# A change to a kernel

A Trainium2 kernel in Tile. Each change is traced through the code before it is run; then its result is given, and at the end why.

## The inputs

From the reference program:

~~~python
D_MODEL = 1024
BATCH = 1
SEQ = 512
DEPTH = 1
DEC_BATCH = 1
DEC_SEQ = 64
PAST_LEN = 1024
CHUNK = 64
D_MIX = D_MODEL
N_HEADS = 8
HEAD_DIM = 64
ATTN_DIM = N_HEADS * HEAD_DIM
IDX_HEADS = 8
IDX_DIM = 64
TOPK_MAX = 256
CONV_DIM = D_MIX - ATTN_DIM
CONV_WIDTH = 31
D_FF = 4 * D_MODEL
Q_BLOCK = CHUNK
EPS = 1e-6
NEG_INF = -1e30
PROJ_SIZES = (ATTN_DIM, ATTN_DIM, ATTN_DIM, IDX_HEADS * IDX_DIM, IDX_DIM, IDX_HEADS, CONV_DIM, CONV_DIM)
PROJ_DIM = int(sum(PROJ_SIZES))
PROJ_SPLITS = tuple(int(v) for v in np.cumsum(PROJ_SIZES)[:-1])
kernel_name = "hybrid_dsa_conformer_stream_step"
_drawn_inputs = setup_inputs
def setup_inputs(seed: int = 0) -> dict:
    key = jax.random.key(seed)
    ks = jax.random.split(key, 24)
    nrm = lambda k, shape, scale: jax.random.normal(k, shape, jnp.float32) * scale
    return {
        "x_prompt": nrm(ks[0], (BATCH, SEQ, D_MODEL), 1.0),
        "x_sample": nrm(ks[1], (DEC_BATCH, DEC_SEQ, D_MODEL), 1.0),
        "c_prompt": nrm(ks[2], (BATCH, D_MODEL), 1.0),
        "c_sample": nrm(ks[3], (DEC_BATCH, D_MODEL), 1.0),
        "cache_k": nrm(ks[4], (DEPTH, DEC_BATCH, PAST_LEN, N_HEADS, HEAD_DIM), 1.0),
        "cache_v": nrm(ks[5], (DEPTH, DEC_BATCH, PAST_LEN, N_HEADS, HEAD_DIM), 1.0),
        "cache_kidx": nrm(ks[6], (DEPTH, DEC_BATCH, PAST_LEN, IDX_DIM), 1.0),
        "state_conv": nrm(ks[7], (DEPTH, DEC_BATCH, CONV_WIDTH - 1, CONV_DIM), 0.5),
        "w_ada": nrm(ks[8], (DEPTH, D_MODEL, 6 * D_MODEL), 0.5 * D_MODEL ** -0.5),
        "b_ada": nrm(ks[9], (DEPTH, 6 * D_MODEL), 0.02),
        "norm1_g": 1.0 + nrm(ks[10], (DEPTH, D_MODEL), 0.02),
        "w_in": nrm(ks[11], (DEPTH, D_MODEL, PROJ_DIM), D_MODEL ** -0.5),
        "conv_w": nrm(ks[12], (DEPTH, CONV_WIDTH, CONV_DIM), CONV_WIDTH ** -0.5),
        "conv_b": nrm(ks[13], (DEPTH, CONV_DIM), 0.02),
        "conv_ln_g": 1.0 + nrm(ks[14], (DEPTH, CONV_DIM), 0.02),
        "conv_ln_b": nrm(ks[15], (DEPTH, CONV_DIM), 0.02),
        "w_out": nrm(ks[16], (DEPTH, D_MIX, D_MODEL), D_MIX ** -0.5),
        "norm2_g": 1.0 + nrm(ks[17], (DEPTH, D_MODEL), 0.02),
        "w_ff1": nrm(ks[18], (DEPTH, D_MODEL, D_FF), D_MODEL ** -0.5),
        "w_ff2": nrm(ks[19], (DEPTH, D_FF, D_MODEL), D_FF ** -0.5),
        "final_g": 1.0 + nrm(ks[20], (D_MODEL,), 0.02),
    }
def setup_inputs(seed=0):
    import zlib
    import numpy as np
    out = dict(_drawn_inputs(seed))
    spreads = {}
    factors = {'cache_k': 3.119,
     'norm1_g': 2.803,
     'conv_b': 8.0,
     'conv_ln_g': 26.945,
     'conv_ln_b': 25.196,
     'norm2_g': 6.245,
     'final_g': 8.379}
    for name, (base, spread) in spreads.items():
        noise = np.random.default_rng([zlib.crc32(name.encode()), seed]).standard_normal(out[name].shape)
        drawn = base * np.exp(spread * noise) if base else spread * noise
        out[name] = __import__('jax').numpy.asarray(drawn.astype(out[name].dtype))
    for name, factor in factors.items():
        out[name] = (out[name] * factor).astype(out[name].dtype)
    return out
~~~

## The kernel

This version passes the check below. Parts that the changes do not touch are left out, as marked.

~~~python
from contextlib import ExitStack
import concourse.bass as bass
import concourse.tile as tile
from concourse import mybir
from concourse._compat import with_exitstack
FT = mybir.dt.float32
FR = mybir.dt.float32r
BF = mybir.dt.bfloat16
I32 = mybir.dt.int32
AF = mybir.ActivationFunctionType
OP = mybir.AluOpType
AX = mybir.AxisListType
D = 1024
NK = 8
SEQ, SAMP = 512, 64
TOK = SEQ + SAMP
HALF = TOK // 2
JS = (slice(0, HALF), slice(HALF, TOK))
LS = (slice(0, 320), slice(320, TOK))
LT = ((0, 128), (128, 128), (256, 64), (320, 128), (448, 128))
SEGS = (((0, HALF, 0),), ((0, SEQ - HALF, 0), (SEQ - HALF, HALF, 1)))
PAST = 1024
KEYS = PAST + SAMP
KH = KEYS // 2
# ... lines 25 to 27 left out
FF = 4096
NP_ = 4
KP = FF // 128 // NP_
# ... lines 31 to 35 left out
UW = HALO + SEQ + HALO + SAMP
CW = UW - HALO
# ... lines 38 to 45 left out
C_Q, C_K, C_V, C_QI, C_KI, C_GA, C_GB = 0, 512, 1024, 1536, 2048, 2120, 2632
WI_SCALE = 0.3535533845424652 * 0.125
SH1, SC1, G1, SH2, SC2, G2 = range(6)
R_B, R_G1, R_G2, R_CB, R_LG, R_LB, R_N = 0, 48, 56, 64, 68, 72, 76
A, B, S = slice(0, 64), slice(64, 128), slice(SEQ, TOK)
def f(ap):
    return ap.bitcast(FT)
def pump(g, n):
    for _ in range(n):
# ... lines 55 to 59 left out
def step_kernel(ctx: ExitStack, tc: tile.TileContext, io):
    nc = tc.nc
    act, dve, pool, pe = nc.scalar, nc.vector, nc.gpsimd, nc.tensor
    def new_pool(stack, name, bufs=1):
        return stack.enter_context(tc.tile_pool(name=name, bufs=bufs, reuse_waits="tile"))
# ... lines 65 to 69 left out
    ps = ctx.enter_context(tc.tile_pool(name="ps", bufs=1, space=bass.MemoryType.PSUM))
    def mt(shape, dt, name, tag="m", bufs=2):
        return med.tile(shape, dt, name=name, tag=tag, bufs=bufs)
    def bank(tag, bufs):
        return ps.tile([128, 512], FT, name="ps_" + tag, tag=tag, bufs=bufs)
# ... lines 75 to 78 left out
    def p_tp():
        return bank("tp", 2)
    def p_av():
        return bank("av", 1)
    def copy_to(eng, out, in_, scale=None):
        if eng is act:
            act.activation(out, in_, AF.Copy, scale=1.0 if scale is None else scale)
        elif eng is pool:
            pool.tensor_scalar(out, in_, 1.0, 1.0, op0=OP.mult, op1=OP.mult)
        elif scale is None:
            eng.tensor_copy(out, in_)
        else:
            eng.tensor_scalar(out, in_, scale, None, op0=OP.mult)
    def sub(eng, out, a, b):
        eng.tensor_tensor(out, a, b, op=OP.subtract)
    x_p, x_s = io["x_prompt"][0], io["x_sample"][0]
    w_ada, w_in, w_out = io["w_ada"][0], io["w_in"][0], io["w_out"][0]
    w_ff1, w_ff2 = io["w_ff1"][0], io["w_ff2"][0]
# ... lines 97 to 102 left out
    for s, ap in enumerate((io["c_prompt"], io["c_sample"])):
# ... lines 104 to 107 left out
    for i in range(5):
        src, n = xtile(i)
        t = stp.tile([128, D], FT, name=f"xtok{i}")
        nc.sync.dma_start(t[:n], src)
        xt.append((t, n))
        for r, ap in parts[2 * i:2 * i + 2]:
            k = ap.shape[1] // 128
            nc.sync.dma_start(rows[r:r + k, :], ap.rearrange("o (n c) -> (o n) c", c=128))
    BLOCKS = ((0, 2), (2, 2), (4, 2), (6, 1), (7, 1))
    def load_block(b):
        f0, nf = BLOCKS[b]
        tiles = []
        for v in range(2):
            for kh in range(2):
                t = stp.tile([128, 4, 256], FT, name="ada", tag="ada", bufs=ADA)[:, :, :128 * nf]
                c0 = 1024 * v + 128 * f0
                nc.sync.dma_start(t, w_ada[512 * kh:512 * kh + 512, c0:c0 + 128 * nf].rearrange("(k p) c -> p k c", p=128))
                tiles.append(t)
        return tiles
    wraw = {}
    def load_w(name, src, r0, c0, n=128):
        raw = wgt.tile([128, NK, 128], FT, name="wraw", tag="wraw", bufs=3)
        nc.sync.dma_start(raw[:, :, :n], src[r0:r0 + 1024, c0:c0 + n].rearrange("(k p) c -> p k c", p=128))
        wraw[name] = (raw, n)
    def split_w(name, hi=None, lo=None, eng=pool):
        raw, n = wraw.pop(name)
        if hi is None:
            hi = wgt.tile([128, NK, 128], FR, name="whi", tag="whi", bufs=2)
            lo = wgt.tile([128, NK, 128], FR, name="wlo", tag="wlo", bufs=2)
        copy_to(act, hi[:, :, :n], raw[:, :, :n])
        sub(eng, lo[:, :, :n], raw[:, :, :n], f(hi[:, :, :n]))
# ... lines 139 to 150 left out
    ada.append(load_block(1))
    load_w("ga0", w_in, 0, C_GA)
    for b in (2, 3, 4):
        ada.append(load_block(b))
# ... lines 155 to 164 left out
    pa = mt([128, 128], FT, "pa")
# ... lines 166 to 172 left out
    cs = cst.tile([128, NK, 32], FT, name="cs")
    pool.memset(cs, 0.0)
    cols = cst.tile([128, 128], FT, name="cols")
    def columns():
        t = p_tp()
# ... lines 178 to 180 left out
        t = p_tp()
# ... lines 182 to 187 left out
    def mod_steps(g, f0, nf, operand):
        w = 128 * nf
        t = p_tp()
# ... lines 191 to 196 left out
        m = mt([128, 512], FT, "modrow", "mr", 1)
        copy_to(act, m[:, :w], t[:, :w])
        yield P["MODL"]
        t = p_tp()
        for c in range(nf):
            pe.matmul(t[:, 4 * c:4 * c + 4], lhsT=m[:, 128 * c:128 * c + 128], rhs=sel, start=True, stop=True)
        r = slice(f0, f0 + nf)
        src = t[:, :4 * nf].rearrange("p (c v s) -> p v s c", v=2, s=2)
        def both(c0):
            return cols[:, None, c0:c0 + nf].to_broadcast([128, 2, nf])
        for v in range(2):
            dve.tensor_tensor(mod[:, 2 * g + v, :, r], src[:, v], both(R_B + 16 * g + 8 * v + f0), op=OP.add)
# ... lines 209 to 212 left out
    hat = stp.tile([128, NK, TOK], FT, name="hat")
    def rms(i):
        t, n = xt[i]
        junk = mt([128, D], BF, "junk")
        r = ssq[:n, i:i + 1]
        act.activation(junk[:n], t[:n], AF.Square, accum_out=r)
# ... lines 219 to 228 left out
            copy_to(act if b else dve, hat[:, 4 * b:4 * b + 4, 128 * i:128 * i + n],
                    p[:, :4 * n].rearrange("p (k c) -> p k c", k=4))
    hT = []
    def modulate(k):
        h = big.tile([128, 2, TOK], FR, name="h", tag="b")
        full = mt([128, TOK], FT, "hfull")
        for s, r in ((0, slice(0, SEQ)), (1, S)):
            a, b = mod[:, SC1, s, k:k + 1], mod[:, SH1, s, k:k + 1]
            act.activation(h[:, 0, r], hat[:, k, r], AF.Identity, scale=a, bias=b)
            dve.tensor_scalar(full[:, r], hat[:, k, r], a, b, op0=OP.mult, op1=OP.add)
        sub(dve, h[:, 1, :], full, f(h[:, 0, :]))
        hT.append(h)
    def mm3(out, w, src, cs_, first, last):
        hi, lo = w
        pe.matmul(out, lhsT=hi, rhs=src[:, 0, cs_], start=first, stop=False)
        pe.matmul(out, lhsT=hi, rhs=src[:, 1, cs_], start=False, stop=False)
        pe.matmul(out, lhsT=lo, rhs=src[:, 0, cs_], start=False, stop=last)
    behind = [None]
    raws, ready, side, flags = [], [], [], set()
    def w_cols(c0):
        return w_in[:, c0:c0 + 128].rearrange("(k p) c -> p k c", p=128)
    def w_rows(hf, mm):
        return w_out[512 * hf:512 * hf + 512, 256 * mm:256 * mm + 256].rearrange("(k p) c -> p k c", p=128)
    def f_rows(src, r0, c0):
        return src[r0:r0 + 1024, c0:c0 + 128].rearrange("(k p) c -> p k c", p=128)
    order = [w_cols(C_QI + 128 * p) for p in range(4)]
    for c in (1, 2, 3):
        order += [w_cols(C_GB + 128 * c), w_cols(C_GA + 128 * c)]
    for p in range(4):
        order += [w_cols(c0 + 128 * p) for c0 in (C_V, C_K, C_Q)]
# ... lines 259 to 271 stand in the diff
        if raws:
            raw = raws.pop(0)
            hi, lo = stay.pop(0)() if len(stay) > len(raws) + len(order) else [
                wgt.tile([128, 1024], FR, name=nm, tag=nm, bufs=2) for nm in ("whi", "wlo")]
            for c in (slice(0, 512), slice(512, 1024)):
                copy_to(act, hi[:, c], raw[:, c])
                behind[0] = (second[0] if c.start else pool).tensor_tensor(lo[:, c], raw[:, c], f(hi[:, c]), op=OP.subtract).ins
            ready.append((hi, lo))
    def take():
        fetch()
        w = ready.pop(0)
        split()
        return w
    def spawn(g, wait=1):
        side.append([wait, g])
    def tick():
        for e in list(side):
            e[0] -= 1
            if e[0] <= 0:
                try:
                    e[0] = next(e[1]) or 1
                except StopIteration:
                    side.remove(e)
    def until(cond):
        while not cond():
            tick()
    def mtile(evac):
        hi, lo = take()
        for j in range(2):
            t = p_acc()
            for k in range(NK):
                c = slice(128 * k, 128 * k + 128)
                mm3(t[:, :HALF], (hi[:, c], lo[:, c]), hT[k], JS[j], k == 0, k == NK - 1)
                tick()
            evac(j, t[:, :HALF], JS[j])
    def evac_stack(dst, scale):
        def go(j, p, cs_):
            copy_to(act, dst[A, 0, cs_], p[A], scale)
            copy_to(act, dst[B, 1, cs_], p[B], scale)
            for o, s, hi in ((dst[B, 0, cs_], A, dst[A, 0, cs_]), (dst[A, 1, cs_], B, dst[B, 1, cs_])):
                if scale is None:
                    sub(dve, o, p[s], f(hi))
# ... lines 314 to 316 left out
    kiw = mt([128, TOK], FT, "kiw")
    kip = big.tile([128, 2, TOK], FR, name="kip", tag="b")
    def evac_ki(j, p, cs_):
# ... lines 320 to 322 left out
        sub(dve, kip[A, 1, cs_], p[A], f(kip[A, 0, cs_]))
        sub(dve, kip[B, 1, cs_], p[A], f(kip[A, 0, cs_]))
    banks = []
    fw = {}
    def first_w(m, eng):
        hl = [stp.tile([128, NK, 128], FR, name=f"fw{m}{z}") for z in range(2)]
# ... lines 329 to 338 left out
    def products(k, *ms):
        h = hT[k]
        for i in ((0, 1), (2,)):
            for m in ms:
                hi, lo, n = fw[m]
                for j in range(2):
                    t = banks[2 * m + j][:n, :HALF]
                    for z in i:
                        w, x = ((hi, 0), (lo, 0), (hi, 1))[z]
                        pe.matmul(t, lhsT=w[:, k, :n], rhs=h[:, x, JS[j]], start=k + z == 0, stop=k == NK - 1 and z == 2)
# ... lines 349 to 352 left out
    def conv_setup():
        t = p_tp()
# ... lines 355 to 358 left out
        for b in range(16):
            for s in range(4):
                pe.matmul(t[32 * s:32 * s + 32, 8 * b:8 * b + 8], lhsT=small[:, 0, 32 * b:32 * b + 32],
                          rhs=ident[:, 32 * s:32 * s + 8], start=True, stop=True, tile_position=(0, 32 * s), skip_group_check=True)
# ... lines 363 to 379 left out
    def step(*todo):
        if not banks:
            banks.extend([p_acc(), p_acc(), p_acc(), p_lg(), p_lg(), p_av()])
        for e in todo:
            if isinstance(e, int):
# ... lines 385 to 399 left out
    fetch()
    fetch()
# ... lines 402 to 405 left out
    split()
    step((5, 1), (5, 2), (6, 0), (7, 0))
    for j in range(2):
        evac_ki(j, banks[j][:, :HALF], JS[j])
# ... lines 410 to 414 left out
    drm = mid.enter_context(tc.tile_pool(name="drm", bufs=1, space=bass.MemoryType.DRAM))
    def dt_(shape, dt, name):
        return mdp.tile(shape, dt, name=name, tag="d", bufs=7)
    def conv_pe(c):
# ... lines 419 to 421 left out
        ud = drm.tile([128, UW + 4], FT, name="ud", tag="ud", bufs=2)
# ... lines 423 to 425 left out
        for h in range(3):
            rps.append(dt_([128, 4, RW], FT, "rep"))
# ... lines 428 to 430 left out
        for h in range(3):
            t = p_av()
            for g in range(8):
                for cg in range(4):
                    pe.matmul(t[32 * cg:32 * cg + 32, :CT], lhsT=wd[:, 8 * cg + g, :], rhs=rps[h][:, cg, 4 * g:4 * g + CT],
                              start=g == 0, stop=g == 7, tile_position=(0, 32 * cg), skip_group_check=True)
# ... lines 437 to 442 left out
    def glu_evac(c):
        u[c] = mdp.tile([128, UW + 4], FT, name="u", tag="u", bufs=4)
# ... lines 445 to 448 left out
        sig = mt([128, TOK], FT, "sig", "m", 2)
        def evac_gb(j, p, cs_):
            act.activation(sig[:, cs_], p, AF.Sigmoid)
        def evac_ga(j, p, cs_):
            for a, b, s in SEGS[j]:
                o = HALO + HALF * j + a + HALO * s
                dve.tensor_tensor(u[c][:, o:o + b - a], p[:, a:b], sig[:, HALF * j + a:HALF * j + b], op=OP.mult)
        return evac_gb, evac_ga
    def conv_state(c):
        t = p_tp()
        for s, o in enumerate((SEQ, SEQ + HALO + SAMP)):
            pe.transpose(t[:HALO, 128 * s:128 * s + 128], u[c][:, o:o + HALO], ident)
        m = mt([128, 2, 128], FT, "cso")
        copy_to(act, m[:HALO], t[:HALO, :256].rearrange("p (s x) -> p s x", s=2))
        for s, nm in enumerate(("conv_prompt", "conv_sample")):
# ... lines 464 to 471 left out
    def conv_taps(c):
        for j in range(W):
            src, w = u[c][:, j:j + CW], cw[:, c, j:j + 1]
            if j == 0:
                dve.tensor_scalar(yc[c], src, w, cols[:, R_CB + c:R_CB + c + 1], op0=OP.mult, op1=OP.add)
            else:
                dve.scalar_tensor_tensor(yc[c], src, w, yc[c], op0=OP.mult, op1=OP.add)
            yield
    ev = glu_evac(0)
    for e, o in zip(ev, (2, 4)):
        for j in range(2):
            e(j, banks[o + j][:, :HALF], JS[j])
    qi = [big.tile([128, 2, TOK], FR, name="qi", tag="b") for _ in range(4)]
    diag = mdp.tile([128, 12, 128], FR, name="diag")
# ... lines 486 to 488 left out
    kic = [dt_([128, 1024], FR, "kic") for _ in range(2)]
    score = [None] + [mdp.tile([128, 512], FT, name="score", tag="pT", bufs=4)[:, :NKEY[i]] for i in (1, 2, 3)]
    dm = [mdp.tile([128, NKEY[i]], FR, name=f"dm{i}") for i in range(4)]
    def keys():
        t = p_tp()
# ... lines 494 to 505 left out
        for b in range(2):
            t = p_tp()
            for c in range(4):
                pe.transpose(t[:, 128 * c:128 * c + 128], ckr[:, 4 * b + c].rearrange("p a d -> p (a d)"), ident)
            r = slice(512 * b, 512 * b + 512)
            copy_to(act, kic[0][:, r], t)
            sub(dve, kic[1][:, r], t, f(kic[0][:, r]))
# ... lines 513 to 518 left out
    def scores():
        qis = dt_([128, 4, 2, SAMP], FR, "qis")
        sacc = dt_([128, KEYS], FT, "sacc")
        sful.append(big.tile([128, KH], FT, name="sful", tag="b"))
        def prompt(h):
            for i in (1, 2, 3):
# ... lines 525 to 529 left out
                r = mt([128, 512], FT, "relu")
                act.activation(r[:, :n], t[:, :n], AF.Relu)
# ... lines 532 to 538 left out
        def sample(p):
            r = dt_([128, KEYS], FT, "srelu")
            lhs = qis[:, p].rearrange("p s t -> p (s t)")
            for c, (a, b) in enumerate(CH):
                t = p_lg() if c < 2 else p_tp()
# ... lines 544 to 546 left out
                act.activation(r[:, a:b], t[:, :b - a], AF.Relu)
# ... lines 548 to 552 left out
        def total():
            for a, b, bank_ in ((0, 512, p_lg), (512, KH, p_tp)):
                t = bank_()
                for s in range(2):
                    pe.matmul(t[64 * s:64 * s + 64, :b - a], lhsT=par[:, :64], rhs=sacc[:, KH * s + a:KH * s + b], start=True,
                              stop=True, tile_position=(0, 64 * s), skip_group_check=True)
# ... lines 559 to 561 left out
        for p in range(4):
            while qdone[0] < p + 1:
# ... lines 564 to 574 left out
    def distance(i):
        n = NKEY[i]
        d = mdp.tile([128, 512], FT, name="dist", tag="pr", bufs=2)[:, :n]
# ... lines 578 to 582 left out
    def topk_prompt():
        def steps(*ts):
            m8 = [sml.tile([128, 8], FT, name="m8", tag="m8") for _ in ts]
# ... lines 586 to 589 left out
        def penalty(i):
            n = NKEY[i]
            pen = mt([128, 512], FT, "pen")
# ... lines 593 to 606 left out
    low = [29, 27, 25, 24] + list(range(22, -1, -2))
    dms = []
    def topk_sample(sful):
# ... lines 610 to 614 left out
        dms.append(big.tile([128, KEYS], FR, name="dms", tag="b"))
        gc = mdp.tile([128, 2, KH], BF, name="gc", tag="sp", bufs=1)
        eq, cum = gc[:, 0], gc[:, 1].bitcast(mybir.dt.int16)
        def swap(dst, src):
            for o, i in ((A, B), (B, A)):
                dve.tensor_scalar(dst[o], src[i], -1.0, None, op0=OP.mult)
        def count(thr, op):
# ... lines 622 to 730 left out
    def attn_prompt(p):
        while p not in st or ("qkv", p) not in flags or ("dm", 1) not in flags:
# ... lines 733 to 758 left out
        def values(i):
            av = p_av()
            pts = [probT.pop(2 * i + s) for s in range(2)]
            for c in range(i + 1):
                for s in range(2):
                    pe.matmul(av[64 * s:64 * s + 64, :128], lhsT=vt[:, c, 64 * s:64 * s + 64],
                              rhs=pts[s][:, 128 * c:128 * c + 128], start=c == 0, stop=c == i, tile_position=(0, 64 * s),
                              skip_group_check=True)
# ... lines 767 to 780 left out
    def attn_sample(p):
        def load(nm, c):
            t = mdp.tile([128, 4, 128], FT, name="ct", tag="ct", bufs=2)
            src = io[nm][0, 0].rearrange("(i p) h d -> p i (h d)", p=128)
# ... lines 785 to 793 left out
        def kturn(c):
# ... lines 795 to 797 left out
            kk[c] = mdp.tile([128, 2, 512], FR, name="kT", tag="kT", bufs=1)
            copy_to(act, kk[c][:, 0], t)
            sub(dve, kk[c][:, 1], t, f(kk[c][:, 0]))
        def logits(c):
# ... lines 802 to 804 left out
            k = kk.pop(c)
            for x, (ql, kl) in enumerate(((0, 0), (0, 1), (1, 0))):
# ... lines 807 to 824 left out
        for b, (a, e) in enumerate(CH):
            t = p_tp()
# ... lines 827 to 830 left out
            pT = mdp.tile([128, 512], FT, name="sprobT", tag="pT", bufs=4)
            copy_to(act if b else dve, pT[:n, :128 * w], t[:n, :128 * w])
            pTs.append((pT, n, w))
            yield P["TT"]
        av = p_av()
        for b, (pT, n, w) in enumerate(pTs):
            for c in range(w):
                for s in range(2):
                    lhs = cv[b][:, c, 64 * s:64 * s + 64] if b < 2 else vsn[:, 128 * p + 64 * s:128 * p + 64 * s + 64]
                    pe.matmul(av[64 * s:64 * s + 64, :64], lhsT=lhs, rhs=pT[:n, 128 * c + 64 * s:128 * c + 64 * s + 64],
                              start=b + c == 0, stop=b == 2, tile_position=(0, 64 * s), skip_group_check=True)
        copy_to(act, mixT[p][:, 0, S], av[:, :64])
        sub(dve, mixT[p][:, 1, S], av[:, :64], f(mixT[p][:, 0, S]))
        flags.add(("sample", p))
        yield
    def mod_rest():
        def load(g, fb):
            tl = []
            for v in range(2):
                t = mdp.tile([128, NK, 128], FT, name="ada2", tag="ada2", bufs=2)
                c0 = 2048 * g + 1024 * v + 128 * fb
                nc.sync.dma_start(t, w_ada[:, c0:c0 + 128].rearrange("(k p) c -> p k c", p=128))
                tl.append(t)
            return tl
        todo = [(g, fb) for g in (1, 2) for fb in range(8)]
        nxt = load(*todo[0])
        yield P["MOD"]
        for i, (g, fb) in enumerate(todo):
            yield from mod_steps(g, fb, 1, lambda v, kh, kk: nxt[v][:, 4 * kh + kk, :])
            if i + 1 < len(todo):
                nxt = load(*todo[i + 1])
            yield P["MOD"]
        flags.add("mod")
    def spread(acc, scale, dst, dg):
        t = p_tp()
# ... lines 866 to 869 left out
        r = sml.tile([128, 8], FT, name="rs", tag="rs", bufs=2)[:, :5]
# ... lines 871 to 875 left out
        ta, tb = p_tp(), p_tp()
        pe.matmul(ta, lhsT=ones, rhs=dg[:, :SEQ], start=True, stop=True)
        pe.matmul(tb[:, :SAMP], lhsT=ones, rhs=dg[:, SEQ:TOK], start=True, stop=True)
# ... lines 879 to 882 left out
    def conv_norm():
        while "taps" not in flags:
            yield
        sm = mdp.tile([128, UW + 4], FT, name="csum", tag="u", bufs=4)
# ... lines 887 to 890 left out
        YR = ((0, SEQ, 0), (SEQ, TOK, SEQ + HALO))
# ... lines 892 to 894 left out
        s2 = mdp.tile([128, UW + 4], FT, name="csq", tag="u", bufs=4)
        for c in range(4):
            for (a, b, o), t in zip(YR, mean):
                sub(dve, yc[c][:, a:b], yc[c][:, o:o + b - a], t[:, :b - a])
            sq = sm if c else s2
            act.activation(sq[:, :TOK], yc[c][:, :TOK], AF.Square)
            if c:
                pool.tensor_tensor(s2[:, :TOK], s2[:, :TOK], sm[:, :TOK], op=OP.add)
        yield P["CN2"]
        yield from spread(s2[:, :TOK], 1.0 / 512.0, sm[:, :TOK], s2[:, :640])
        for c in range(4):
            y = yc[c][:, :TOK]
            dve.tensor_tensor(y, y, sm[:, :TOK], op=OP.mult)
            act.activation(y, y, AF.Silu, bias=cols[:, R_LB + c:R_LB + c + 1], scale=cols[:, R_LG + c:R_LG + c + 1])
        flags.add("norm")
    def mix_conv():
        for c in range(4):
            m = big.tile([128, 2, TOK], FR, name="mixc", tag="b")
            copy_to(act, m[:, 0], yc[c][:, :TOK])
            sub(dve, m[:, 1], yc[c][:, :TOK], f(m[:, 0]))
            mixC.append(m)
    x1 = []
    def residual_in():
        for _ in range(4):
            x1.append(big.tile([128, 2, TOK], FT, name="x1", tag="b"))
        todo = [(b, i) for b in range(2) for i in range(5)]
        xs = []
        def load():
            if todo:
                b, i = todo.pop(0)
                src, n = xtile(i)
                t = dt_([128, 512], FT, "xre")
                nc.sync.dma_start(t[:n], src[:, 512 * b:512 * b + 512])
                xs.append((t, n))
        load()
        load()
        for b in range(2):
            for i in range(5):
                t, n = xs.pop(0)
                q = p_tp()
# ... lines 935 to 942 left out
    def residual(t, r, m, g):
        xm = x1[m // 2][:, m % 2]
        for s, a, b in ((0, r.start, min(r.stop, SEQ)), (1, max(r.start, SEQ), r.stop)):
            if a < b:
                dve.scalar_tensor_tensor(xm[:, a:b], t[:, a - r.start:b - r.start], mod[:, g, s, m:m + 1], xm[:, a:b],
                                         op0=OP.mult, op1=OP.add)
    def out_half(src, done):
        late = []
        for mm in range(4):
            hi, lo = take()
            for m in (2 * mm, 2 * mm + 1):
                for j in range(2):
                    t = p_acc()
                    for k in range(4):
                        c = slice(256 * k + 128 * (m % 2), 256 * k + 128 * (m % 2) + 128)
                        mm3(t[:, :HALF], (hi[:, c], lo[:, c]), src[k], JS[j], k == 0, k == 3)
                        tick()
                    late.append((t, JS[j], m, G1))
                    if ("x1", m // 4) not in flags and len(late) == 3:
                        until(lambda: ("x1", m // 4) in flags)
                    if ("x1", m // 4) in flags:
                        while late:
                            residual(*late.pop(0))
                    done(m, j)
    def prepare():
        for i, b in enumerate(low):
# ... lines 969 to 978 left out
        for p in range(4):
            for s in range(2):
                r = slice(64 * s, 64 * s + 64)
# ... lines 982 to 986 left out
    def convs_pe():
        for c in PEC:
            while "scores" not in flags or ("glu", c) not in flags:
# ... lines 990 to 992 left out
    def convs():
        taps = [conv_taps(c) for c in range(4)]
        yield P["S0"]
        for _ in range(P["T0"]):
            next(taps[0])
            yield P["TPE"]
        while "prompt" not in flags:
            yield
        for c in VEC:
            for _ in range(W - P["T0"] if c == 0 else W):
# ... lines 1003 to 1033 left out
    ffp = new_pool(late, "ff")
    def ft_(shape, dt, name):
        return ffp.tile(shape, dt, name=name, tag="d", bufs=23)
# ... lines 1037 to 1040 left out
    s2 = ft_([128, TOK], FT, "s2x")
    h2 = [ft_([128, 2, TOK + 2], FR, "h2") for _ in range(NK)]
    for m, h in enumerate(h2):
        copy_to(act, h[:, 0, TOK:], mod[:, SH2, :, m])
    for m, h in enumerate(h2):
        sub(dve, h[:, 1, TOK:], mod[:, SH2, :, m], f(h[:, 0, TOK:]))
    owed = []
    def settle():
        while owed:
            owed.pop(0)()
    def norm2(m, j):
        xm, h, r = x1[m // 2][:, m % 2], h2[m], JS[j]
        settle()
        q = p_tp()[:, :HALF]
        segs = [(slice(HALF * j + o, HALF * j + e), mod[:, SC2, s, m:m + 1]) for o, e, s in SEGS[j]]
        for c, a in segs:
            act.activation(h[:, 0, c], xm[:, c], AF.Copy, scale=a)
        act.activation(q, xm[:, r], AF.Square)
        def rest():
            for c, a in segs:
                dve.scalar_tensor_tensor(h[:, 1, c], xm[:, c], a, f(h[:, 0, c]), op0=OP.mult, op1=OP.subtract)
            if m == 0:
                copy_to(dve, s2[:, r], q)
            else:
                dve.tensor_tensor(s2[:, r], q, s2[:, r], op=OP.add)
        owed.append(rest)
    out_half(mixT, norm2)
    settle()
    rbc = ft_([128, TOK], FT, "rbc")
    dg = ft_([128, 640], FT, "dg2")
    turns = [0]
    def p_ff():
        turns[0] += 1
        return (p_av, p_lg, p_lg, p_acc, p_acc, p_acc)[turns[0] % 6]()
    def weight():
        return [w.rearrange("p (k c) -> p k c", k=NK) for w in take()]
    def group(t, w, src, r, ks):
        for k in ks:
            mm3(t, (w[0][:, k], w[1][:, k]), src[k], r, k == 0, k == NK - 1)
    FRONT, LAST = range(NK - 1), range(NK - 1, NK)
    JX = (slice(0, HALF), slice(HALF, TOK + 2))
    def ff1(ts, parts=(range(NK),)):
        w = weight()
        for ks in parts:
            for j in (1, 0):
                if j not in ts:
                    ts[j] = p_ff()[:, :HALF + 2 * j]
                group(ts[j], w, h2, JX[j], ks)
            yield
    def ff1_evac(ts):
        a = ft_([128, 2, TOK], FR, "a")
        z = mt([128, TOK], FT, "z")
        bs = sml.tile([128, 2], FT, name="bs", tag="bs")
        copy_to(dve, bs, ts[1][:, HALF:HALF + 2])
        def half(j):
            r, q = JS[j], ts[j][:, :HALF]
            dve.tensor_tensor(z[:, r], q, rbc[:, r], op=OP.mult)
            settle()
            for o, e, s in SEGS[j]:
                y = z[:, HALF * j + o:HALF * j + e]
                act.activation(y, y, AF.Relu, bias=bs[:, s:s + 1])
            act.activation(q, z[:, r], AF.Square)
            def rest():
                copy_to(dve, a[:, 0, r], q)
                sub(dve, a[:, 1, r], q, f(a[:, 0, r]))
            owed.append(rest)
# ... lines 1107 to 1110 left out
    OPS = ("11", "12", "22", "s1", "s2", "s3", "s4")
    ops = {}
    def normalize(i):
        full[i] = ft_([128, 2, TOK], FT, "full")
        for z in range(2):
            m, y = i + 4 * z, full[i][:, z]
            dve.tensor_tensor(y, x1[m // 2][:, m % 2], rbc, op=OP.mult)
            for r, s in ((slice(0, SEQ), 0), (S, 1)):
                act.activation(y[:, r], y[:, r], AF.Identity, scale=mod[:, SC2, s, m:m + 1], bias=mod[:, SH2, s, m:m + 1])
    def operands():
        for n, o in enumerate(OPS):
            ops[o] = [big.tile([128, 2, TOK], FR, name="op", tag="b") if 2 * n + e < 9 else ft_([128, 2, TOK], FR, "op")
                      for e in range(2)]
        for i in range(4):
            a11, a21 = full[i][:, 0, JS[0]], full[i][:, 0, JS[1]]
            a12, a22 = full[i][:, 1, JS[0]], full[i][:, 1, JS[1]]
            t = ft_([128, 4, HALF], FT, "sums")
            c = slice(HALF * (i % 2), HALF * (i % 2) + HALF)
            def put(o, src):
                x = ops[o][i // 2]
                copy_to(act, x[:, 0, c], src)
                sub(dve, x[:, 1, c], src, f(x[:, 0, c]))
            dve.tensor_tensor(t[:, 0], a21, a22, op=OP.add)
            sub(dve, a21, a11, a21)
            sub(dve, t[:, 1], t[:, 0], a11)
            sub(dve, t[:, 2], a12, t[:, 1])
            yield
            put("11", a11)
            put("12", a12)
            yield
            put("22", a22)
            put("s3", a21)
            yield
            put("s1", t[:, 0])
# ... lines 1145 to 1258 stand in the diff
        fetch()
        fetch(spare)
        w = ready.pop(0)
        if m == NK - 2:
            split()
        return [v.rearrange("p (k c) -> p k c", k=NK) for v in w]
    def first_layer():
        t0, t1 = {}, {}
        g = ff1(t0, (FRONT, LAST))
        scales = spread(s2, 1.0 / D, rbc, dg)
        next(g)
        pump(scales, 1)
        pump(g, 2)
        pump(ff1(t1), 2)
        pump(scales, 2)
        a_ = [ff1_evac(t0)]
        t2 = {}
        pump(ff1(t2), 2)
        a_ += [ff1_evac(t1), ff1_evac(t2)]
        while len(a_) < KP:
            t = {}
            pump(ff1(t), 2)
            a_.append(ff1_evac(t))
            if len(a_) in (4, 5, 6, 7):
                normalize(len(a_) - 4)
        settle()
        return a_
    def second_layer(ws, ms, a_, rs):
        gs = [(m, r, p_ff()[:, :r.stop - r.start]) for m in ms for r in rs]
        for m, r, t in gs:
            group(t, ws[m], a_, r, FRONT)
# ... lines 1290 to 1298 stand in the diff
                second_layer(ws, (m,), a_, JS[::-1])
                pump(prep, 2)
            else:
                for r in JS:
                    t = p_ff()[:, :HALF]
# ... lines 1304 to 1317 stand in the diff
    nc.sync.dma_start(fg, bass.AP(tensor=g.tensor, offset=g.offset, ap=[[0, 128], [1, D]]))
    fs = cst.tile([128, 5, 8], FT, name="fs")
    def final(i, o, n, ks, y, p):
        t = p()
        w = 128 * len(ks)
        for c, k in enumerate(ks):
            pe.transpose(t[:n, 128 * c:128 * c + 128], x1[k // 2][:, k % 2, o:o + n], ident)
        r = slice(128 * ks[0], 128 * ks[0] + w)
        dve.tensor_tensor(y[:n, r], t[:n, :w], fg[:n, r], op=OP.mult)
        junk = mt([128, 512], FT, "junk2")
        act.activation(junk[:n, :w], t[:n, :w], AF.Square, accum_out=fs[:n, i, ks[0] // 2:ks[0] // 2 + 1])
    def finish(i0, i1, ys):
        n = LT[i0][1]
        v = fs[:n, i0:i1]
        dve.tensor_reduce(v[:, :, 4:5], v[:, :, :4], axis=AX.X, op=OP.add)
        act.activation(v[:, :, 5:6], v[:, :, 4:5], AF.Sqrt, bias=eps[:n], scale=1.0 / D)
        dve.reciprocal(v[:, :, 6:7], v[:, :, 5:6])
        for i, y in zip(range(i0, i1), ys):
            o = LT[i][0]
            dve.tensor_scalar(y[:n, :512], y[:n, :512], fs[:n, i, 6:7], None, op0=OP.mult)
            act.activation(y[:n, 512:], y[:n, 512:], AF.Copy, scale=fs[:n, i, 6:7])
            for c in (slice(0, 512), slice(512, D)):
                if o < SEQ:
                    nc.sync.dma_start(io["y_prompt"][0, o:min(o + n, SEQ), c], y[:min(n, SEQ - o), c])
                if o + n > SEQ:
                    nc.sync.dma_start(io["y_sample"][0, :, c], y[SEQ - o:n, c])
    pool.memset(fs, 0.0)
    ws = [weight(), weight()]
    second_layer(ws, (0, 1), a_, LS[:1])
    for m in range(2, NK):
        ws.append(weight())
        t = p_ff()[:, :320]
        group(t, ws[m], a_, LS[0], range(NK))
        residual(t, LS[0], m, G2)
    ys = [ft_([128, D], FT, "y") for _ in range(2)]
    for m in range(NK):
        t = p_ff()[:, :TOK - 320]
        group(t, ws[m], a_, LS[1], range(NK))
        residual(t, LS[1], m, G2)
        if m < 3:
            o, n = LT[m]
            y = ft_([128, D], FT, "y")
            final(m, o, n, (0, 1, 2, 3), y, p_lg)
            final(m, o, n, (4, 5, 6, 7), y, p_tp)
            finish(m, m + 1, (y,))
        for ks in ((0, 1, 2, 3), (4, 5, 6), (7,)):
            if ks[-1] == m:
                for i, p in ((3, p_lg), (4, p_tp)):
# ... lines 1366 to 1368 left out
_INS = ["x_prompt", "x_sample", "c_prompt", "c_sample", "cache_k", "cache_v", "cache_kidx", "state_conv", "w_ada",
        "b_ada", "norm1_g", "w_in", "conv_w", "conv_b", "conv_ln_g", "conv_ln_b", "w_out", "norm2_g", "w_ff1",
        "w_ff2", "final_g"]
# ... lines 1372 to 1375 left out
def kernel(**inputs):
# ... lines 1377 to 1381 left out
    for name in _INS:
# ... lines 1383 to 1386 left out
        io[name] = nc.dram_tensor(name, a.shape, mybir.dt.from_np(a.dtype), kind="ExternalInput").ap()
    for name, shape in _OUTS:
        io[name] = nc.dram_tensor(name, shape, FT, kind="ExternalOutput").ap()
# ... lines 1390 to 1392 left out
    return tuple(r.results[0][name] for name, _ in _OUTS)
~~~

## The check

Each version is built for the chip and then run in the instruction-level simulator with its race detector on. The run must end, and the outputs must be finite and agree with the reference within bounds. A version can fail by a data race, a semaphore race, a deadlock, NaN or inf, wrong values, a read of memory that it has not written, or a refusal by the build. The simulator fills memory that was never written with NaN and refuses most reads of bytes that still belong to an earlier tile. Tile gives a tile its slot at its first write; tiles of one tag take their slots in the order in which the code first writes them, while other ready work may be reordered; a deadlock over slots is found when the kernel is built.

## Change 1, to the kernel above

~~~diff
--- before.py
+++ after.py
@@ -259,13 +259,22 @@
     order += [w_rows(hf, mm) for hf in (1, 0) for mm in range(4)]
     for part in range(NP_):
         order += [f_rows(w_ff1, 0, 128 * (KP * part + m)) for m in range(KP)]
-        order += [f_rows(w_ff2, 128 * KP * part, 128 * m) for m in range(NK)]
+        if part in (0, NP_ - 1):
+            order += [f_rows(w_ff2, 128 * KP * part, 128 * m) for m in range(NK)]
+        else:
+            for m in range(NK):
+                v = w_ff2[128 * KP * part:128 * KP * part + 1024, 128 * m:128 * m + 128].rearrange("(k e p) c -> p e k c", p=128, e=2)
+                order.append([v[:, 0], v[:, 1]])
     stay = []
     def fetch(home=None):
         if order:
             raw = home() if home else wgt.tile([128, 1024], FT, name="wraw", tag="wraw", bufs=3)
             src = order.pop(0)
-            nc.sync.dma_start(raw.rearrange("p (k c) -> p k c", k=src.shape[1]), src)
+            if not isinstance(src, list):
+                src = [src]
+            w = 1024 // len(src)
+            for e, v in enumerate(src):
+                nc.sync.dma_start(raw[:, w * e:w * e + w].rearrange("p (k c) -> p k c", k=v.shape[1]), v)
             raws.append(raw)
     second = [pool]
     def split():
@@ -1145,114 +1154,191 @@
             put("s2", t[:, 1])
             put("s4", t[:, 2])
             yield
+    def spare():
+        return ft_([128, 1024], FT, "wraw2")
     pairs, blocks = {}, {}
+    KINDS = [("in", 1), ("out", 1), ("in", 2), ("out", 2), ("in", 3)]
+    PAIRS = KP // 2
+    line = []
+    for n, (kind, part) in enumerate(KINDS):
+        o = PAIRS * n
+        if kind == "out":
+            line += [(o, 0), (o + 1, 0), (o, 2), (o, 1), (o, 4), (o, 3), (o + 1, 2), (o, 5), (o, 6),
+                     (o + 1, 1), (o + 1, 4), (o + 1, 3), (o + 2, 0), (o + 1, 5), (o + 1, 6)]
+            line += [(o + 2, b) for b in range(1, 7)] + [(o + 3, b) for b in range(7)]
+        else:
+            line += [(o + q, b) for q in range(PAIRS) for b in range(7)]
+    END = len(line)
+    due, count = {}, [0]
+    def at(g, rank, fn, *args):
+        count[0] += 1
+        due.setdefault(g, []).append((rank, count[0], fn, args))
+    def perform(g):
+        while due.get(g):
+            due[g].sort(key=lambda e: e[:2])
+            _, _, fn, args = due[g].pop(0)
+            fn(*args)
     def bring(q):
-        b0, b1 = raws.pop(0), raws.pop(0)
-        x = p_tp()
-        copy_to(act, x, b1[:, :512])
-        pairs[q] = [b0[:, :512], b0[:, 512:], b1[:, :512], b1[:, 512:], x]
-    def sums(q, n):
-        if n == 2:
-            pairs[q].append(p_tp())
-        b11, b21, b12, b22, x, *y = pairs[q]
-        out, u, v = ((b12, b22, x), (x, x, b11), (y and y[0], b22, x), (y and y[0], b21, y and y[0]))[n]
-        sub(dve, out, u, v)
+        if q not in pairs:
+            pairs[q] = [raws.pop(0), raws.pop(0), None, None]
+        return pairs[q]
+    def half_of(q, n):
+        b0, b1 = bring(q)[:2]
+        return (b0[:, :512], b0[:, 512:], b1[:, :512], b1[:, 512:])[n]
+    def sum1(q):
+        bring(q)[2] = ft_([128, 512], FT, "wsum")
+        sub(pool, pairs[q][2], half_of(q, 2), half_of(q, 0))
+    def sum2(q):
+        x = pairs[q][3] = p_tp()
+        copy_to(act, x, half_of(q, 3))
+        sub(dve, x, x, pairs[q][2])
+    def sum3(q):
+        b12 = half_of(q, 2)
+        sub(pool, b12, half_of(q, 3), b12)
+    def sum4(q):
+        x = pairs[q][3]
+        sub(dve, x, half_of(q, 1), x)
     def block(g):
-        q, b = g // 7, g % 7
-        b11, b21, b12, b22, x, y = pairs[q] if len(pairs[q]) == 6 else pairs[q] + [None]
-        src = (b11, y, b21, b12, x, y, b22)[b]
+        q, b = line[g]
+        src = pairs[q][3 if b in (1, 5) else 2] if b in (1, 4, 5) else half_of(q, {0: 0, 2: 1, 3: 2, 6: 3}[b])
         nm = ("whi", "wlo")[g % 2]
         w = blocks[g] = wgt.tile([128, 1024], FR, name=nm, tag=nm, bufs=2).rearrange("p (z c) -> p z c", z=2)
         copy_to(act, w[:, 0], src)
-        return lambda: sub(dve if b in (1, 4, 5) else pool, w[:, 1], src, f(w[:, 0]))
+        return lambda: sub(dve if b in (1, 5) else pool, w[:, 1], src, f(w[:, 0]))
+    def block_at(g, h):
+        late_ = []
+        at(g, 1, lambda: late_.append(block(h)))
+        at(g, 9, lambda: late_.pop()())
+    for h, (q, b) in enumerate(line):
+        g = h - 3 if h != 2 else 0
+        block_at(g, h)
+        if b == 1:
+            at(h - 6, 0, sum1, q)
+            at(h - 4, 8, sum2, q)
+        if b == 3:
+            at(h - 5, 0, sum3, q)
+        if b == 5:
+            at(h - 6, 8, sum4, q)
+    for q in range(len(KINDS) * PAIRS):
+        at(7 * q + 1, 9, fetch)
+        if q < len(KINDS) * PAIRS - 2:
+            at(7 * q + 1, 9, fetch, spare)
+    def last_split():
+        second[0] = dve
+        split()
+        second[0] = pool
+    at(END - 2, 9, last_split)
     MOVING = ("11", "s2", "12", "s3", "s1", "22", "s4")
+    opa = {}
     def early(n):
-        if n == 0:
-            bring(0)
-            sums(0, 0)
-            sums(0, 1)
-        else:
-            sums(0, 2)
-            for g in range(2):
-                block(g)()
-    def made(q, a, r):
-        act.activation(q, q, AF.Relu)
-        act.activation(q, q, AF.Square)
-        copy_to(act, a[:, 0, r], q)
-        owed.append(lambda: sub(dve, a[:, 1, r], q, f(a[:, 0, r])))
-    def fast_layer():
-        a_ = []
-        end = 7 * (KP // 2)
-        bk = old = None
-        for g in range(end + 2):
-            q, s = g // 7, g % 7
-            if s == 0:
-                old, bk = bk, {}
-            if g < end:
-                if s in (0, 1, 4):
-                    bk[s] = p_ff()[:, :HALF]
-                t = bk[(0, 1, 0, 1, 4, 1, 4)[s]]
-                w, x = blocks.pop(g), ops[MOVING[s]]
-                for k in range(4):
-                    c = slice(128 * k, 128 * k + 128)
-                    r = slice(HALF * (k % 2), HALF * (k % 2) + HALF)
-                    for n, (z, y) in enumerate(((0, 0), (0, 1), (1, 0))):
-                        pe.matmul(t, lhsT=w[:, z, c], rhs=x[k // 2][:, y, r], start=s in (0, 1, 4) and k + n == 0,
-                                  stop=k == 3 and n == 2, skip_group_check=True)
-            if s == 1 and g < end:
-                bk["y"] = mt([128, 2, HALF], FT, "y3")
-                copy_to(act, bk["y"][:, 0], bk[0])
-            todo = [block(h) for h in ((2, 3) if g == 0 else (g + 3,)) if h < end]
-            if s == 0 and old:
-                dve.tensor_tensor(old[4], old[4], old["u"], op=OP.add)
-                settle()
-                made(old[1], a_[-2], JS[1])
-            if s == 1 and old:
-                settle()
-                made(old[4], a_[-1], JS[0])
-            if g >= end:
-                continue
-            if s == 1:
-                sums(q, 3)
-            if s == 2:
-                bk["u"] = mt([128, 2, HALF], FT, "u2")[:, 0]
-                dve.tensor_tensor(bk["u"], bk[1], bk["y"][:, 0], op=OP.add)
-            if s == 3:
+        for g in ((-5,), (-3, -2), (-1,))[n]:
+            perform(g)
+    def small_(name):
+        return ffp.tile([128, HALF], FT, name=name, tag="va", bufs=2)
+    def into(o, i):
+        if i % 2 == 0:
+            opa[o, i // 2] = ft_([128, 2, TOK], FR, "opa")
+        c = slice(HALF * (i % 2), HALF * (i % 2) + HALF)
+        x = opa[o, i // 2]
+        return x[:, 0, c], x[:, 1, c]
+    def fast(first, a_=None):
+        kind, part = KINDS[first // PAIRS]
+        bk = [{} for _ in range(PAIRS)]
+        g0 = 7 * first
+        for g in range(g0, g0 + 7 * PAIRS):
+            Q, b = line[g]
+            i = Q - first
+            k_ = bk[i]
+            if b in (0, 1, 4):
+                k_[b] = p_ff()[:, :HALF]
+            t = k_[(0, 1, 0, 1, 4, 1, 4)[b]]
+            w = blocks.pop(g)
+            for k in range(4):
+                c = slice(128 * k, 128 * k + 128)
+                r = slice(HALF * (k % 2), HALF * (k % 2) + HALF)
+                x = ops[MOVING[b]][k // 2] if kind == "in" else opa[MOVING[b], k // 2]
+                for n, (z, y) in enumerate(((0, 0), (0, 1), (1, 0))):
+                    pe.matmul(t, lhsT=w[:, z, c], rhs=x[:, y, r], start=b in (0, 1, 4) and k + n == 0,
+                              stop=k == 3 and n == 2, skip_group_check=True)
+            evac(g, b, i, k_, kind, a_, kind == "in" and a_ is None and i == PAIRS - 1)
+            perform(g)
+    HOME = {"11": (0, 0), "22": (1, 1), "21": (0, 1), "12": (1, 0)}
+    def evac(g, b, i, k_, kind, a_, hurry):
+        h = int(not hurry)
+        summed = kind == "in" and a_ is None
+        def add(out, x, y):
+            dve.tensor_tensor(out, x, y, op=OP.add)
+        def rise(key):
+            act.activation(k_[key], k_[key], AF.Relu)
+            act.activation(k_[key], k_[key], AF.Square)
+            if summed and key == 0:
+                k_["a"] = small_("va")
+                copy_to(act, k_["a"], k_[0])
+        def pieces(d, rank, key, o, e=1):
+            to = []
+            def high():
+                if summed:
+                    to.extend(into(o, i))
+                else:
+                    t, j = a_[2 * i + HOME[o][0]], JS[HOME[o][1]]
+                    to.extend((t[:, 0, j], t[:, 1, j]))
+                copy_to(act, to[0], k_[key])
+            def low():
+                sub(dve, to[1], k_[key], f(to[0]))
+            at(g + d, rank, high)
+            at(g + d + e, 3 if e else rank + 1, low)
+        def result(d, key, o):
+            if kind == "out":
+                at(g + 1, 2, lambda: residual(k_[key], JS[HOME[o][1]], 2 * i + HOME[o][0], G2))
+                return
+            at(g + d, 2, rise, key)
+            if o != "21" or not summed:
+                pieces(d, 2, key, o)
+        def keep():
+            k_["y"] = mt([128, 2, HALF], FT, "y3")
+            copy_to(act, k_["y"][:, 0], k_[0])
+        def second_():
+            k_["u"] = small_("u2") if kind == "out" else mt([128, 2, HALF], FT, "u2")[:, 0]
+            add(k_["u"], k_[1], k_["y"][:, 0])
+        def third():
+            add(k_["y"][:, 1], k_[1], k_["y"][:, 0])
+        def fourth():
+            k_[5] = p_ff()[:, :HALF]
+            add(k_[5], k_[4], k_["y"][:, 1])
+        def sums():
+            add(k_[5], k_[5], k_["b"])
+            sub(dve, k_["a"], k_[5], k_["a"])
+            sub(dve, k_[0], k_[0], k_["b"])
+        turned = kind == "out" and i < 2
+        if b == 0:
+            at(g + 1, 0, keep)
+        if b == 1:
+            at(g + 1, 0, second_)
+        if b == 2:
+            if kind == "in" and not summed:
                 a_ += [ft_([128, 2, TOK], FR, "a") for _ in range(2)]
-                made(bk[0], a_[-2], JS[0])
-                late_ = owed.pop()
-            if s == 4:
-                dve.tensor_tensor(bk["y"][:, 1], bk[1], bk["y"][:, 0], op=OP.add)
-                owed.append(late_)
-            if s == 5:
-                bk[5] = p_ff()[:, :HALF]
-                dve.tensor_tensor(bk[5], bk[4], bk["y"][:, 1], op=OP.add)
-            if s == 6:
-                made(bk[5], a_[-1], JS[1])
-                late_ = owed.pop()
-                dve.tensor_tensor(bk[1], bk[1], bk["y"][:, 0], op=OP.add)
-                owed.append(late_)
-            if s in (2, 4):
-                settle()
-            if q + 1 < KP // 2 and s in (2, 3, 4):
-                if s == 2:
-                    bring(q + 1)
-                for n in {2: (), 3: (0, 1), 4: (2,)}[s]:
-                    sums(q + 1, n)
-            for e in todo:
-                e()
-            if s == 4:
-                fetch()
-                if q < KP // 2 - 2:
-                    fetch(spare)
-            if q == KP // 2 - 1 and s == 5:
-                second[0] = dve
-                split()
-                second[0] = pool
-        settle()
-        return a_
-    def spare():
-        return ft_([128, 1024], FT, "wraw2")
+            result(1, 0, "11")
+        if b == 3:
+            at(g + 1, 0, third)
+        if b == (3 if turned else 4):
+            at(g + 1, 1, fourth)
+            result(2, 5, "22")
+        if b == 5:
+            if summed:
+                k_["b"] = ffp.tile([128, HALF], FT, name="vb", tag="vb")
+            b_ = "b" if summed else 1
+            at(g + 1, 0, lambda: add(k_[b_], k_[1], k_["y"][:, 0]))
+            result(2, b_, "21")
+            if summed:
+                at(g + 2 + h, 4, sums)
+                for o, key in (("s2", "a"), ("s1", 5), ("s3", 0)):
+                    pieces(3 + h, 5, key, o, h)
+        if b == 6:
+            at(g + 1, 0, lambda: add(k_[4], k_[4], k_["u"]))
+            result(1 + h, 4, "12")
+            if summed:
+                at(g + 2 + 2 * h, 7, lambda: sub(dve, k_[4], k_[4], k_["a"]))
+                pieces(3 + 2 * h, 5, 4, "s4", h)
     def weight2(m):
         if m < NK - 2:
             return weight()
@@ -1290,9 +1376,9 @@
         for m, r, t in gs:
             group(t, ws[m], a_, r, LAST)
             residual(t, r, m, G2)
-    for part in range(NP_ - 1):
-        a_ = fast_layer() if part else first_layer()
-        prep = iter(()) if part else operands()
+    if True:
+        a_ = first_layer()
+        prep = operands()
         for m in range(NK):
             ws = {m: weight2(m)}
             if m == 0:
@@ -1304,14 +1390,18 @@
                     group(t, ws[m], a_, r, range(NK))
                     residual(t, r, m, G2)
                     pump(prep, 1 + (m < 3))
-                    if m == NK - 2 + (r is JS[0]) and m >= NK - 2:
-                        early(m - NK + 2)
+                    if m == NK - 1 or m == NK - 2 and r is JS[1]:
+                        early((m == NK - 1) + (m == NK - 1 and r is JS[1]))
     def kept(m):
         if m >= 4:
             return [big.tile([128, 1024], FR, name="wl", tag="b") for _ in range(2)]
         return [ft_([128, 1024], FR, "wl") for _ in range(2)]
     stay += [lambda m=m: kept(m) for m in range(NK)]
-    a_ = fast_layer()
+    a_ = []
+    for n in range(len(KINDS)):
+        fast(PAIRS * n, a_ if n == len(KINDS) - 1 else None)
+    for g in range(END, END + 4):
+        perform(g)
     second[0] = dve
     fg = ft_([128, D], FT, "fg")
     g = io["final_g"]
~~~

### Trace

1. Hunks in order.
 - `order`: `w_ff2` tiles of parts 1 and 2 become lists of two views; `fetch` issues one DMA per view into a `wraw` or `wraw2` tile.
 - Weight sums: `line`, `due`, `at`, `perform`, `sum1`..`sum4`, `block` replace `bring`/`sums`. Touched: tag "d" (`wsum`, `wraw2`), `p_tp`, `whi`/`wlo`.
 - `fast`/`evac` replace `fast_layer`: `p_ff` banks, tag "m" (`y3`, `u2`), new tags "va" (2) and "vb" (1), `opa` in "d".
 - The driver: one `first_layer`, `early` in three parts, five `fast` calls, then `perform` of END..END+3.

2. DMA shapes. "(k e p) c -> p e k c" over 1024 rows gives k=4; `v[:, 0]` is [128,4,128], w=512, and `raw[:, 512*e:512*e+512]` is viewed with k=4. Both halves are filled. Half e holds hidden chunks 2k+e. `into` puts pair i at `opa[o, i//2]`, half i%2, so index k=i. Weight row and operand agree. Plain sources keep w=1024.

3. `line`. PAIRS=4. An "out" stage has 15+6+7=28 entries, each of 4 pairs with b=0..6 once, so END=140 and `g0 = 7*first` is right for every stage.

4. Are the weight sums ordered? Natural pair q: `sum1` at 7q-5 (b12-b11), `sum2` 7q-3, block b1 at 7q-2, `sum3` 7q-2 (b22-b12, after `sum1`), `sum4` 7q-1 rank 8 (after b1's low part, rank 9 at 7q-2). Block b3 is at 7q, b4 at 7q+1, b5 at 7q+2. Turned pair o: `sum1` g0-3, `sum2` g0-1, b1 block g0, `sum3` g0 rank 0, `sum4` g0+1, b5 block g0+4. Pair o+1: 3, 5, 6, 6, 7, 10 past g0. The four formulas equal the old ones. For q=0 the keys are -5, -3, -2, -1, exactly what `early` performs; h=2 goes to g=0.

5. Raw supply. Before `early(0)`, `weight2(6)` has fetched two tiles and split one, so pair 0 needs one carried tile or its replacement. With R raws carried, R+3 exist after `weight2(7)`; the old code needed four by g=2, hence R≥1. New demand: 4 by g=2, 6 by g=9, and 12 by g=26, where `block` (5,0) pops. Supply at g=22 is R+3+8≥12. Sufficient. Over 20 pairs 38 fetches occur; with R=1 that makes 42, leaving two last-part tiles for `last_split` at 138 and the following `take`, the old lookahead. There `len(stay)`=8 exceeds 1+6, so `kept` is used.

6. `wraw` has 3 slots, one tile per pair. Fetch at 7q+1 needs pair q-1 finished; its last block is at 7q-4. In the turned stage pair o ends at g0+5 before the fetch at g0+8, pair o+1 at g0+11 before g0+15. With R=2 the parity shifts: the spare then holds a first half, last read by `sum4` (g0+1 rank 8) before the rank 9 fetch. Closed either way.

7. `whi`/`wlo`: block h is written after matmul h-3, and slot reuse needs h-4. `p_tp`: x lives 7q-3..7q+2, turned g0-1..g0+4 then g0+5..g0+10; two banks suffice.

8. Does "d" overflow its 23 slots? In the first out stage: 14-9=5 `ops` tiles; `opa` has 7 names × 2 = 14; `wraw2` of three pairs; one `wsum`. The sum is 23. At g0+3=31, `wsum(5)` is written with pairs 4, 5, 6 live and `wsum(4)` read last at g=29: 23. Before that, s4 of i=2 allocates at g=25, when pair 3 ended at 24: 22. At g0+8 pair 4 has ended (g0+5); at g0+9 `wsum(5)` ended at g0+7. Never 24 in code order, which is the first-write order within a tag. `opa` of the next stage is first written at stage +3, after all reads of the old one. The first-layer `a` tiles are consumed before g=3. The last stage holds 8 `a` tiles instead of 14 `opa`.

9. Operand timing, the riskiest place: matmul g precedes `perform(g)`. Hurried pair i=3, g0=7q+7: "11" is complete by 7q+4; "12" low at g0+1, read at g0+2; s2, s1, s3 high and low at g0+1, read at g0+3, +4, +5; s4 at g0+2, read at g0+8; "22" low at g0, read at g0+7. All are earlier. Are values overwritten too soon? "22" low is rank 3 at g0, `sums` rank 4; "12" low rank 3 at g0+1, the s4 subtraction rank 7. For unhurried pairs "12" low is 7q+9 and the subtraction 7q+10. Closed.

10. Values. k5=C22+C21=s1; a=s1-C11=s2; k0=C11-C21=s3; k4=C12-s2=s4, matching `operands`. `keep` runs before b2 (g0+1 against g0+2; g0+2 against g0+6), `second_` before b3 (g0+4 against g0+5), `third` before b5, `fourth` before b6. `HOME` matches the old `JS` and `a_` homes, and `residual` gets m=2i or 2i+1. Each b=0,1,4 starts a group in its own bank; as the Trainium skill's PSUM page says, later matmuls without the start flag accumulate on written columns, and engine reads do not alter the bits.

11. Bank reuse at distance six. Unhurried: k4(q+1) at 7q+11 replaces k0(q), last read 7q+10; k0(q+2) at 7q+14 replaces k4(q), 7q+12. At the turn: k1(o) g0+3 replaces k0(q), g0+1; k5(o) g0+6 replaces k4(q), g0+2; k0(o+2) g0+12 replaces k0(o+1), g0+7; k1(o+2) g0+15 replaces k4(o), g0+9; k0(o+3) g0+21 replaces k4(o+1), g0+15. The sequence is free of a slot cycle.

12. Tag "m" (2): turned y3(o) ends g0+8, y3(o+1) g0+14; y3(o+2) comes at g0+13 into the first. The in stage's `u2` ends at g0 rank 0, before y3(o) at g0+1. "va": C11 copies live 7q+3..7q+10, two slots; `u2` of out g0+4..g0+9, then g0+10. "vb" is read last at 7q+8, rewritten at 7q+13.

13. Legality. The PSUM page of the Trainium skill allows one PSUM tensor input: `add(k_[5], k_[4], y)`, `k_[0]-b`, `k_[5]-a` each pair PSUM with SBUF. Pool touches only SBUF (`half_of`, `wsum`); b1 and b5, in PSUM, go to `dve`. `opa` is FR, written by act and dve.

14. Space: "va" and "vb" add 3×1152=3456 bytes per partition; pool totals are left out and no sum can be formed. Rounding: a second Winograd level of one step on split products loses little.

15. Tail: last b6 at 139 gives the add at 140, rise 141, low 142; `perform` reaches 143. Nothing remains queued.

16. No fault follows from the printed lines. The riskiest access is the hurried `opa` write, closed by `pieces(3 + h, 5, key, o, h)` with h=0. Residual risks are the exact 23 slots and unseen SBUF space. The forecast is a pass.

Verdict before the run: it passes the check (chance of passing: 80 in 100).

### Result

The version passed the check.

## Why change 1 passed

A near version read memory that it had not written, or went out of bounds:

~~~text
RuntimeError: Attempt to read data for sbuf tensor vb_6920 (id: 680) accessed memory that's potentially conflicting with
  - kT_4986 (line 807, id: 533)
~~~

From that version to this one:

~~~diff
--- before.py
+++ after.py
@@ -1327,7 +1327,7 @@
             if summed:
                 k_["b"] = ffp.tile([128, HALF], FT, name="vb", tag="vb")
-            key = "b" if summed else 1
-            at(g + 1, 0, lambda: add(k_[key], k_[1], k_["y"][:, 0]))
-            result(2, key, "21")
+            b_ = "b" if summed else 1
+            at(g + 1, 0, lambda: add(k_[b_], k_[1], k_["y"][:, 0]))
+            result(2, b_, "21")
             if summed:
                 at(g + 2 + h, 4, sums)
~~~

The deciding rule comes from Python and the printed code: a lambda run later reads an enclosing name's value at that later time. `at` only queues work; `perform` runs it after `evac` has returned.

In the b == 5 branch the queued add is `lambda: add(k_[b_], k_[1], k_["y"][:, 0])`. Nothing rebinds `b_` in `evac`, so when `summed` the add writes `k_["b"]`, the tile "vb", at g + 1, before `rise` reads it at g + 2 and `sums` reads it at g + 2 + h.

In the near version that name was `key`, and the same function then runs `for o, key in (("s2", "a"), ("s1", 5), ("s3", 0))`. The queued add found `key` equal to 0 and wrote C21 into `k_[0]`, so nothing had written "vb" before its first read. `result(2, key, "21")` had passed "b" by value, so `rise` still read "vb".

The message fits: it names a read of `vb_6920` on bytes conflicting with `kT_4986`, an earlier tile. The first offending read is likely the Relu in `rise`; the message does not name the instruction. With `summed` false the loop does not run and the key stayed 1.

On a chip. No chip run of this version is shown, and a pass in the simulator leaves that open.

The trace in hindsight. The forecast was right, by tracing schedule, slots, banks and values (steps 4 and 8 to 12). No step asked what name the queued lambdas hold when run, which was the line that failed in the near version; steps 10 and 12 took the write of "vb" for granted.

R in step 5 rests on left-out lines, and the rounding sentence of step 14 is a guess. The pass settles the 23 slots, the space and the rounding for this check.

To carry over. When a change queues lambdas to run after their function has returned, check every name each lambda captures for a later rebinding in that function, loop variables included, and confirm the queued write still targets the tile that later steps read.
